# A change to a kernel

A Trainium2 kernel in Tile for eight cores. Each change is traced through the code before it is run; then its result is given, and at the end why.

## The inputs

From the reference program:

~~~python
D_MODEL = 1024
BATCH = 1
SEQ = 2048
DEPTH = 1
HEAD_DIM = 64
MIX_WIDTH = D_MODEL
N_MIXERS = 4
HEADS_PER_MIXER = MIX_WIDTH // (N_MIXERS * HEAD_DIM)
GROUP_WIDTH = HEADS_PER_MIXER * HEAD_DIM
N_HEADS_TOTAL = N_MIXERS * HEADS_PER_MIXER
QUERY_BLOCK = 128
NUM_BUCKETS = 32
REL_MAX_DIST = 2048
DILATED_CONFIGS = ((128, 1), (512, 4), (2048, 16))
SWA_WINDOW = 128
SWA_KV_HEADS = HEADS_PER_MIXER // 2
DIFF_QK_DIM = HEAD_DIM // 2
CMP_LEN = 32
CMP_STRIDE = 16
CMP_HIDDEN = 256
SLC_BLOCK = 64
SLC_TOPK = 16
NSA_WINDOW = 512
NSA_BRANCHES = 3
RMS_EPS = 1e-6
NEG_INF = -1e30
FORCE_SELECT = 1e9
TINY = 1e-30
PROJ_SIZES = (
    GROUP_WIDTH, GROUP_WIDTH, GROUP_WIDTH,
    GROUP_WIDTH, SWA_KV_HEADS * HEAD_DIM, SWA_KV_HEADS * HEAD_DIM,
    GROUP_WIDTH, GROUP_WIDTH, GROUP_WIDTH,
    GROUP_WIDTH, HEAD_DIM, HEAD_DIM, HEAD_DIM, HEAD_DIM, HEAD_DIM, HEAD_DIM,
    HEADS_PER_MIXER * NSA_BRANCHES,
    MIX_WIDTH,
)
PROJ_WIDTH = sum(PROJ_SIZES)
def setup_float32(seed: int = 0) -> dict:
    key = jax.random.key(0)
    ks = jax.random.split(key, 15)
    nrm = lambda k, shape, sc: sc * jax.random.normal(k, shape, jnp.float32)
    return {
        'x': nrm(ks[0], (BATCH, SEQ, D_MODEL), 1.0),
        'rel_bias_table': nrm(ks[1], (NUM_BUCKETS, N_HEADS_TOTAL), 0.5),
        'norm_w': 1.0 + nrm(ks[2], (DEPTH, D_MODEL), 0.02),
        'w_in': nrm(ks[3], (DEPTH, D_MODEL, PROJ_WIDTH), D_MODEL ** -0.5),
        'w_out': nrm(ks[4], (DEPTH, MIX_WIDTH, D_MODEL), MIX_WIDTH ** -0.5),
        'qk_gain': 1.0 + nrm(ks[5], (DEPTH, 8, HEAD_DIM), 0.02),
        'qk_gain_diff': 1.0 + nrm(ks[6], (DEPTH, 2, DIFF_QK_DIM), 0.02),
        'attn_sinks': nrm(ks[7], (DEPTH, HEADS_PER_MIXER), 1.0),
        'diff_lambda': nrm(ks[8], (DEPTH, 4, DIFF_QK_DIM), 0.1),
        'diff_subln': 1.0 + nrm(ks[9], (DEPTH, HEAD_DIM), 0.02),
        'cmp_pos': nrm(ks[10], (DEPTH, 2, CMP_LEN, HEAD_DIM), 0.02),
        'cmp_w1': nrm(ks[11], (DEPTH, 2, CMP_LEN * HEAD_DIM, CMP_HIDDEN), (CMP_LEN * HEAD_DIM) ** -0.5),
        'cmp_b1': nrm(ks[12], (DEPTH, 2, CMP_HIDDEN), 0.02),
        'cmp_w2': nrm(ks[13], (DEPTH, 2, CMP_HIDDEN, HEAD_DIM), CMP_HIDDEN ** -0.5),
        'cmp_b2': nrm(ks[14], (DEPTH, 2, HEAD_DIM), 0.02),
    }
def setup_float32(seed=0):
    import zlib
    import numpy as np
    out = dict(_drawn_inputs(seed))
    spreads = {}
    factors = {'norm_w': 5.385,
     'qk_gain': 8.0,
     'qk_gain_diff': 8.0,
     'attn_sinks': 8.0,
     'diff_lambda': 4.771,
     'diff_subln': 8.0,
     'cmp_pos': 8.0,
     'cmp_b1': 8.0,
     'cmp_b2': 8.0}
    for name, (base, spread) in spreads.items():
        noise = np.random.default_rng([zlib.crc32(name.encode()), seed]).standard_normal(out[name].shape)
        drawn = base * np.exp(spread * noise) if base else spread * noise
        out[name] = __import__('jax').numpy.asarray(drawn.astype(out[name].dtype))
    for name, factor in factors.items():
        out[name] = (out[name] * factor).astype(out[name].dtype)
    return out
def setup_inputs():
    return {k: jnp.asarray(v).astype(jnp.bfloat16) for k, v in setup_float32(0).items()}
~~~

## The kernel

This version passes the check below. Parts that the changes do not touch are left out, as marked.

~~~python
import math
import ml_dtypes
import numpy as np
import concourse.bass as bass
from concourse import mybir
F32 = mybir.dt.float32
BF = mybir.dt.bfloat16
FH = mybir.dt.float16
OP = mybir.AluOpType
AF = mybir.ActivationFunctionType
AX = mybir.AxisListType
RG = [list(range(8))]
NEG = -1e30
EPS = 1e-6
DBG = {}
def input_shard_spec():
    return {}
def _bucket(d):
    n = np.maximum(d, 0)
    nf = np.maximum(n, 1).astype(np.float32)
    large = 16 + (np.log(nf / np.float32(16)) / np.float32(math.log(128.0)) * np.float32(16)).astype(np.int32)
    large = np.minimum(large, 31)
    return np.where(n < 16, n, large)
def _onehot_main():
    z = np.arange(1152)
    d = np.concatenate([2 * (1023 - z), 2 * (1023 - z) + 1])
    oh = np.zeros((38, 2304), np.float32)
    oh[_bucket(d), np.arange(2304)] = 1.0
    oh[32] = np.where(d < 0, NEG, 0)
    oh[33] = np.where(d > 127, NEG, 0)
    oh[34] = np.where(d > 511, NEG, 0)
    w = (d <= 128).astype(int) + ((d % 4 == 0) & (d <= 512)) + ((d % 16 == 0) & (d <= 2048))
    oh[35] = np.where((w == 0) & (d >= 0), NEG, 0)
    lw = np.log(np.maximum(w, 1)).astype(np.float32)
    hi = lw.astype(ml_dtypes.bfloat16).astype(np.float32)
    oh[36] = hi
    oh[37] = lw - hi
    return oh.astype(ml_dtypes.bfloat16)
def _onehot_cmp():
    oh = np.zeros((33, 16, 256), np.float32)
    for rr in range(16):
        k = 125 - np.arange(256)
        d = 16 * k + (16 - rr)
        oh[_bucket(d), rr, np.arange(256)] = 1.0
        oh[32, rr] = np.where(d < 0, NEG, 0)
    return oh.reshape(33, 4096).astype(ml_dtypes.bfloat16)
def _perms():
    I = np.eye(128)
    pk = np.zeros((128, 128))
    ps = np.zeros((128, 128))
# ... lines 51 to 60 left out
def kernel(tc, ins, outs):
    nc = tc.nc
    x, w_in, w_out = ins["x"], ins["w_in"], ins["w_out"]
    out = outs[0]
    pid = nc.partition_id()
    hd = pid // 2
    par = pid % 2
    V, S, G, T, SY = nc.vector, nc.scalar, nc.gpsimd, nc.tensor, nc.sync
    def dbg(name, ap, dtype):
        if name in DBG:
            t = nc.dram_tensor(name, [int(s) for s in ap.shape], dtype)
            SY.dma_start(out=t[tuple(slice(None) for _ in ap.shape)], in_=ap)
    c_oh = nc.inline_tensor(_onehot_main(), name="c_oh")
    c_ohc = nc.inline_tensor(_onehot_cmp(), name="c_ohc")
# ... lines 75 to 82 left out
    eb[np.arange(1024) // 32, np.arange(1024)] = 1
    c_e = nc.inline_tensor(eb.astype(ml_dtypes.bfloat16), name="c_e")
    u = np.arange(64) - 32
    strip = np.zeros((128, 2, 64), np.float32)
# ... lines 87 to 92 left out
    tie = np.stack([1 + (32 - jj) * 2.0**-21, (33 - jj) * 1e-36]).astype(np.float32)
    c_tie = nc.inline_tensor(tie, name="c_tie")
    sel2 = np.zeros((128, 2))
    sel2[33, 0] = 1
    sel2[32, 1] = 1
    c_sel2 = nc.inline_tensor(sel2.astype(ml_dtypes.bfloat16), name="c_sel2")
    vd32 = nc.dram_tensor("vd32", [2304], F32)
    vdb = nc.dram_tensor("vdb", [5, 2304], BF)
    vdc = nc.dram_tensor("vdc", [4, 4096], BF)
    from contextlib import ExitStack
    es = ExitStack()
    cp = es.enter_context(tc.sbuf_pool(name="const", bufs=1))
    ap_ = es.enter_context(tc.sbuf_pool(name="arena", bufs=1))
    pbig = es.enter_context(tc.psum_pool(name="pbig", bufs=2))
    ppt = es.enter_context(tc.psum_pool(name="ppt", bufs=2))
    psm = es.enter_context(tc.psum_pool(name="psm", bufs=2))
    def big():
        return pbig.tile([128, 1024], F32, name="big")
    def ptt():
        return ppt.tile([128, 1024], FH, name="ptt")
    def sml():
        return psm.tile([128, 512], F32, name="sml")
    K = 1024
    R0 = 0
    R1 = R0 + 40 * K
    R2 = R1 + 16 * K
    R3 = R2 + 13 * K
    R4 = R3 + 16 * K
    R5 = R4 + 16 * K
    R6 = R5 + 13 * K
    R7 = R6 + 8 * K + 128
    class Reg:
        def __init__(self, base):
            self.o = base
        def __call__(self, name, shape, dtype, bufs=1):
            n = int(np.prod(shape[1:])) * (4 if dtype == F32 else 2)
            n = (n + 31) // 32 * 32
            t = ap_.tile(shape, dtype, name=name, bufs=bufs, offset=self.o)
            self.o += n * bufs
            return t
    class Ring:
        def __init__(self, reg, name, shape, dtype, bufs):
            self.a = (name, shape, dtype, bufs, reg.o)
            n = int(np.prod(shape[1:])) * (4 if dtype == F32 else 2)
            reg.o += (n + 31) // 32 * 32 * bufs
        def __call__(self):
            name, shape, dtype, bufs, o = self.a
            return ap_.tile(shape, dtype, name=name, bufs=bufs, offset=o)
    perm = cp.tile([128, 6, 128], FH, name="perm")
    permb = cp.tile([128, 128], BF, name="permb")
    RCV = cp.tile([128, 16, 512], FH, name="RCV")
    RCVD = cp.tile([128, 16, 256], FH, name="RCVD")
    RM = cp.tile([128, 16, 64], BF, name="RM")
    BA = cp.tile([128, 768], F32, name="BA")
    BAn = cp.tile([128, 4, 2, 64], F32, name="BAn")
    BB = cp.tile([128, 3, 2, 64], BF, name="BB")
    BC = cp.tile([128, 16, 2, 64], BF, name="BC")
    BD = cp.tile([128, 16, 2, 64], BF, name="BD")
    BW = cp.tile([128, 6, 2, 64], BF, name="BW")
    E = cp.tile([128, 1024], BF, name="E")
    sg = cp.tile([128, 4, 2, 2, 128], FH, name="sg")
    OCT = cp.tile([128, 2, 4, 128], FH, name="OCT")
    sel2t = cp.tile([128, 2], BF, name="sel2t")
    lam = cp.tile([128, 1], F32, name="lam")
    sinkc = cp.tile([128, 1], F32, name="sinkc")
    nsink = cp.tile([128, 1], F32, name="nsink")
    gC = cp.tile([128, 1], F32, name="gC")
    gm = cp.tile([128, 6], F32, name="gm")
    CF = cp.tile([128, 8, 2], F32, name="CF")
    epst = cp.tile([128, 1], F32, name="epst")
    mhalf = cp.tile([128, 1], F32, name="mhalf")
    Id = perm[:, 0, :]
    Pk = perm[:, 1, :]
    Pks = perm[:, 2, :]
    Rev = perm[:, 3, :]
    Pc = perm[:, 4, :]
    r7 = Reg(R7)
    r7x = Reg(R7)
    xt = []
    for hf in range(2):
        t = r7x(f"xt{hf}", [128, 1024], BF)
        SY.dma_start(out=t[:], in_=x[0, bass.ds(pid * 128 + hf * 1024, 128), :])
        xt.append(t)
    r7.o = r7x.o
    S.dma_start(out=perm[:], in_=c_perm[:, :].rearrange("p (a b) -> p a b", a=6))
    xT = r7("xT", [128, 8, 256], FH)
    SD = [Reg(R7 + 1280 * i)(f"SD{i}", [128, 10, 64], FH) for i in range(2)]
    wv = w_in[0].rearrange("(k d) c -> d k c", d=128)
    WT = {}
    def loadw(reg, c0, c1):
        t = reg(f"W{c0}", [128, 8, c1 - c0], BF)
        SY.dma_start(out=t[:], in_=wv[:, :, c0:c1])
        WT[c0] = t
    r0 = Reg(R0)
    loadw(Reg(R4), 2048, 2700)
    loadw(r0, 1280, 2048)
    loadw(r0, 0, 768)
    loadw(r0, 768, 1280)
    V.memset(epst[:], EPS)
    V.memset(mhalf[:], -0.5)
    nw = cp.tile([128, 8], BF, name="nw")
    S.dma_start(out=nw[:], in_=ins["norm_w"][0, :].rearrange("(k d) -> d k", d=128), allow_slow_non_contiguous=True)
    r1 = Reg(R1)
    oh = r1("oh", [38, 2304], BF)
    vbb = r1("vbb", [5, 2304], BF)
    r2 = Reg(r1.o)
    ohc = r2("ohc", [33, 4096], BF)
    vb32 = r2("vb32", [1, 2304], F32)
    vcb = Reg(R1)("vcb", [4, 4096], BF)
    tab = cp.tile([38, 9], BF, name="tab")
    S.dma_start(out=oh[:], in_=c_oh[:, :])
    S.dma_start(out=tab[32:38, :], in_=c_ext[:, :])
    rbt = ins["rel_bias_table"]
    SY.dma_start(out=tab[0:32, 0:4], in_=bass.AP(tensor=rbt[:, :].tensor, offset=hd, ap=[[16, 32], [4, 4]]), allow_slow_non_contiguous=True)
    S.dma_start(out=tab[0:32, 5:9], in_=rbt[:, 12:16], allow_slow_non_contiguous=True)
    S.dma_start(out=ohc[:], in_=c_ohc[:, :])
    V.tensor_copy(out=tab[0:32, 4:5], in_=tab[0:32, 3:4])
    qg = ins["qk_gain"]
    g11 = cp.tile([11, 128], BF, name="g11")
    S.dma_start(out=g11[0:8, :].rearrange("a (b c) -> a b c", b=2), in_=bass.AP(tensor=qg[0].tensor, offset=0, ap=[[64, 8], [0, 2], [1, 64]]))
    S.dma_start(out=g11[8:10, :].rearrange("a (b c) -> a b c", b=4), in_=bass.AP(tensor=ins["qk_gain_diff"][0].tensor, offset=0, ap=[[32, 2], [0, 4], [1, 32]]))
    S.dma_start(out=g11[10:11, :].rearrange("a (b c) -> a b c", b=2), in_=bass.AP(tensor=ins["diff_subln"][:, :].tensor, offset=0, ap=[[64, 1], [0, 2], [1, 64]]))
    posr = cp.tile([32, 2, 64], BF, name="posr")
    S.dma_start(out=posr[:], in_=ins["cmp_pos"][0].rearrange("k l d -> l k d"))
    dl = cp.tile([128, 4, 32], BF, name="dl")
    S.dma_start(out=dl[:], in_=ins["diff_lambda"][0].rearrange("a b -> (a b)").partition_broadcast(128).rearrange("p (a b) -> p a b", a=4))
    sk_b = cp.tile([128, 1], BF, name="sk_b")
    SY.dma_start(out=sk_b[:], in_=ins["attn_sinks"][0, bass.ds(hd, 1)].partition_broadcast(128), allow_slow_non_contiguous=True)
    S.dma_start(out=sel2t[:], in_=c_sel2[:, :])
    G.memset(E[:], 0.0)
    S.dma_start(out=E[0:32, :], in_=c_e[:, :])
    tiet = cp.tile([128, 2, 32], F32, name="tiet")
    S.dma_start(out=tiet[:], in_=c_tie[:, :].rearrange("a b -> (a b)").partition_broadcast(128).rearrange("p (a b) -> p a b", a=2))
    b1 = r7("b1", [128, 512], BF)
    S.dma_start(out=b1[:], in_=ins["cmp_b1"][0].rearrange("a b -> (a b)").partition_broadcast(128))
    b2 = r7("b2", [128, 128], BF)
    S.dma_start(out=b2[:], in_=ins["cmp_b2"][0].rearrange("a b -> (a b)").partition_broadcast(128))
    osq = r7.o
    sqr = Ring(r7, "sq", [128, 640], F32, 2)
    small = es.enter_context(tc.sbuf_pool(name="small", bufs=2))
    def rstd(dst, ss, inv):
        S.activation(dst, ss, AF.Ln, bias=epst[:], scale=inv)
        S.activation(dst, dst, AF.Exp, scale=-0.5)
    nwf = cp.tile([128, 8], F32, name="nwf")
    V.tensor_copy(out=nwf[:], in_=nw[:])
    for hf in range(2):
        junk = big()
        ss = small.tile([128, 1], F32, name="xss")
        S.activation(junk[:], xt[hf][:], AF.Square, accum_out=ss[:])
        rs = small.tile([128, 1], F32, name="xrs")
        rstd(rs[:], ss[:], 1.0 / 1024)
        dg = small.tile([128, 128], FH, name="dg")
        V.tensor_scalar_mul(dg[:], Id, rs[:])
        pt = big()
        for k in range(8):
            T.matmul(pt[:, k * 128 : (k + 1) * 128], lhsT=xt[hf][:, k * 128 : (k + 1) * 128], rhs=dg[:], start=True, stop=True)
        V.tensor_tensor(
            out=xT[:, :, hf * 128 : (hf + 1) * 128],
            in0=pt[:].rearrange("p (k t) -> p k t", k=8),
            in1=nwf[:].unsqueeze(2).broadcast_to([128, 8, 128]),
            op=OP.mult,
        )
    dbg("d_xT", xT[:], FH)
    gps = sml()
    T.matmul(gps[:, 0:11], lhsT=g11[:], rhs=perm[0:11, 0, 0:11], start=True, stop=True)
    T.matmul(gps[:, 64:96], lhsT=posr[:].rearrange("p a b -> p (a b)"), rhs=perm[0:32, 0, 0:32], start=True, stop=True)
    gains = cp.tile([128, 11], F32, name="gains")
    posT = cp.tile([128, 2, 16], F32, name="posT")
    V.tensor_copy(out=gains[:], in_=gps[:, 0:11])
    V.tensor_copy(out=posT[:].rearrange("p a b -> p (a b)"), in_=gps[:, 64:96])
    G.tensor_tensor(out=gm[:, 0:2], in0=gains[:, 0:4:2], in1=gains[:, 1:4:2], op=OP.mult)
    G.tensor_tensor(out=gm[:, 2:5], in0=gains[:, 5:8], in1=gains[:, 4:5].broadcast_to([128, 3]), op=OP.mult)
    G.tensor_tensor(out=gm[:, 5:6], in0=gains[:, 8:9], in1=gains[:, 9:10], op=OP.mult)
    G.tensor_scalar_mul(gm[:, 0:5], gm[:, 0:5], 0.125)
    G.tensor_scalar_mul(gm[:, 5:6], gm[:, 5:6], 32.0**-0.5)
    G.memset(gC[:], 1.0)
    G.tensor_scalar_mul(gC[0:64, :], gains[0:64, 10:11], 1.0 - (0.8 - 0.6 * math.exp(0.0)))
    dlp = cp.tile([128, 2, 32], F32, name="dlp")
    V.tensor_tensor(out=dlp[:], in0=dl[:, 0::2, :], in1=dl[:, 1::2, :], op=OP.mult)
    dls = cp.tile([128, 2], F32, name="dls")
    V.tensor_reduce(out=dls[:], in_=dlp[:], axis=AX.X, op=OP.add)
    dle = cp.tile([128, 2], F32, name="dle")
    S.activation(dle[:], dls[:], AF.Exp)
    G.tensor_tensor(out=lam[:], in0=dle[:, 1:2], in1=dle[:, 0:1], op=OP.subtract)
    G.tensor_scalar(out=lam[:], in0=lam[:], scalar1=1.0, scalar2=-(0.8 - 0.6 * math.exp(0.0)), op0=OP.mult, op1=OP.add)
    G.tensor_copy(out=sinkc[:], in_=sk_b[:])
    G.tensor_scalar_mul(nsink[:], sk_b[:], -1.0)
    for a in range(3):
        ps = big()
        n = min(1024, 2304 - a * 1024)
        for b in range(0, n, 512):
            nn = min(512, n - b)
            T.matmul(ps[0:5, b : b + nn], lhsT=tab[:, 0:5], rhs=oh[:, a * 1024 + b : a * 1024 + b + nn], start=True, stop=True)
        S.copy(out=vbb[:, a * 1024 : a * 1024 + n], in_=ps[0:5, 0:n])
        V.tensor_copy(out=vb32[:, a * 1024 : a * 1024 + n], in_=ps[0:1, 0:n])
    SY.dma_start(out=vd32[:].unsqueeze(0), in_=vb32[:])
    SY.dma_start(out=vdb[:, :], in_=vbb[:])
    for a in range(4):
        ps = big()
        for b in range(2):
            T.matmul(ps[0:4, b * 512 : b * 512 + 512], lhsT=tab[0:33, 5:9], rhs=ohc[:, a * 1024 + b * 512 : a * 1024 + b * 512 + 512], start=True, stop=True)
        S.copy(out=vcb[:, a * 1024 : (a + 1) * 1024], in_=ps[0:4, :])
    SY.dma_start(out=vdc[:, :], in_=vcb[:])
    vdt, vbt, vct = vd32[:].tensor, vdb[:, :].tensor, vdc[:, :].tensor
    def toep(t, off, n):
        return bass.AP(tensor=t, offset=off, ap=[[1, 128], [1, n]])
    oth = 1152 + (1 - par)
    r2 = Reg(R2)
    BCt = r2("BCt", [128, 2, 1024], BF)
    BDt = r2("BDt", [128, 2, 1024], BF)
    BWt = r2("BWt", [128, 2, 384], BF)
    BBt = r2("BBt", [128, 2, 192], BF)
    evn = par * 1152
    odd = (1 - par) * 1153
    SY.dma_start(out=BA[:], in_=toep(vdt, 0, 768))
    gv = lambda ap: ap.rearrange("p (g j) -> p g j", j=64)
    SY.dma_start(out=BAn[:, :, 0, :], in_=bass.AP(tensor=vdt, offset=768, ap=[[1, 128], [64, 4], [1, 64]]))
    SY.dma_start(out=BAn[:, :, 1, :], in_=bass.AP(tensor=vdt, offset=oth + 768, ap=[[1, 128], [64, 4], [1, 64]]))
    SY.dma_start(out=BBt[:, 0, :], in_=toep(vbt, 2304 + 832, 192))
    SY.dma_start(out=BBt[:, 1, :], in_=toep(vbt, oth + (2304 + 832), 192))
    for t, row, lo, n in ((BCt, 2, 0, 1024), (BWt, 4, 640, 384), (BDt, 3, 0, 1024)):
        SY.dma_start(out=t[:, 0, :], in_=toep(vbt, evn + row * 2304 + lo, n))
        SY.dma_start(out=t[:, 1, :], in_=toep(vbt, odd + row * 2304 + lo, n))
    for t, tt in ((BB, BBt), (BC, BCt), (BW, BWt), (BD, BDt)):
        V.tensor_copy(out=t[:].rearrange("p g o j -> p o g j"), in_=tt[:].rearrange("p o (g j) -> p o g j", j=64))
    r5 = Reg(R5)
    ST = [r5(f"ST{hf}", [128, 4, 10, 64], FH) for hf in range(2)]
    gat = cp.tile([128, 2, 12], FH, name="gat")
    def proj(hf, c0, c1):
        ps = big()
        for b in range(c0, c1, 512):
            nn = min(512, c1 - b)
            for k in range(8):
                T.matmul(ps[:, b - c0 : b - c0 + nn], lhsT=xT[:, k, hf * 128 : (hf + 1) * 128], rhs=WT[c0][:, k, b - c0 : b - c0 + nn], start=(k == 0), stop=(k == 7))
        return ps
    def rms(src, nb, w):
        sq = sqr()
        sv = sq[:, 0 : nb * w]
        S.activation(sv, src, AF.Square)
        ss = small.tile([128, 16], F32, name="ss")
        V.tensor_reduce(out=ss[:, 0:nb], in_=sv.rearrange("p (n w) -> p n w", w=w), axis=AX.X, op=OP.add)
        rs = small.tile([128, 16], F32, name="rs")
        rstd(rs[:, 0:nb], ss[:, 0:nb], 1.0 / w)
        return rs
    osk = r7.o
    SKN = r7("SKN", [128, 2, 2, 128], FH)
    SKD = r7("SKD", [128, 2, 256], FH)
    qn = r7("qn", [128, 2, 2, 128], FH)
    RKV = Reg(R6)("RKV", [128, 4112], FH)
    G.memset(RKV[:, 4096:4112], 0.0)
    for hf in range(2):
        ps = proj(hf, 2048, 2700)
        st, sd = ST[hf], SD[hf]
        rs = rms(ps[:, 0:640], 10, 64)
        S.copy(out=sd[:, 4:6, :], in_=ps[:, 256:384].rearrange("p (h d) -> p h d", h=2))
        kvv = ps[:, 384:640].rearrange("p (a k d) -> p a k d", a=2, k=2)
        S.copy(out=sd[:, 8:10, :], in_=kvv[:, :, 1, :])
        V.tensor_tensor(out=sd[:, 6:8, :], in0=kvv[:, :, 0, :], in1=rs[:, 6:10:2].unsqueeze(2).broadcast_to([128, 2, 64]), op=OP.mult)
        V.tensor_tensor(out=sd[:, 0:4, :], in0=ps[:, 0:256].rearrange("p (h d) -> p h d", h=4), in1=rs[:, 0:4].unsqueeze(2).broadcast_to([128, 4, 64]), op=OP.mult)
        G.tensor_copy(out=st[:, :, 5, :], in_=sd[:, 0:4, :])
        th = small.tile([128, 12], F32, name="th")
# ... lines 354 to 359 left out
        pt = ptt()
        T.transpose(pt[:, 0:128], sdf[:, 256:384], Id)
        T.transpose(pt[:, 128:256], sdf[:, 384:512], Pk)
        for a in range(2):
            T.transpose(pt[:, 256 + a * 128 : 384 + a * 128], sdf[:, a * 128 : a * 128 + 128], Rev)
        pv = sml()
        T.matmul(pv[:, 0:128], lhsT=Pk, rhs=sdf[:, 512:640], start=True, stop=True)
        for uu in range(2):
            V.tensor_tensor(
                out=SKN[:, uu, hf, :].rearrange("p (e l) -> p e l", l=16),
                in0=pt[:, 0:128].rearrange("p (e l) -> p e l", l=16),
                in1=posT[:, uu, :].unsqueeze(1).broadcast_to([128, 8, 16]),
                op=OP.add,
            )
        S.copy(out=SKD[:, hf, 0:128], in_=pt[:, 128:256])
        S.copy(out=SKD[:, hf, 128:256], in_=pv[:, 0:128])
        V.tensor_scalar_mul(qn[:, hf, :, :], pt[:, 256:512].rearrange("p (a t) -> p a t", a=2), gm[:, 2:3])
    RK4 = RKV[:, 0:4096].rearrange("p (t r c) -> p t r c", t=4, r=8)
# ... lines 378 to 384 left out
    SND = Reg(R1)("SND", [128, 8, 2, 512], FH)
    for hf in range(2):
        st = ST[hf]
        ps = proj(hf, 1280, 2048)
        rs = rms(ps[:, 0:512], 16, 32)
        for a, slot in ((0, 4), (1, 2)):
            V.tensor_tensor(
                out=st[:, :, slot, :].rearrange("p h (c d) -> p h c d", c=2),
                in0=ps[:, a * 256 : a * 256 + 256].rearrange("p (h c d) -> p h c d", h=4, c=2),
                in1=rs[:, a * 8 : a * 8 + 8].rearrange("p (h c) -> p h c", c=2).unsqueeze(3).broadcast_to([128, 4, 2, 32]),
                op=OP.mult,
            )
        S.copy(out=st[:, :, 9, :], in_=ps[:, 512:768].rearrange("p (h d) -> p h d", h=4))
        ps = proj(hf, 0, 768)
        qk = ps[:, 0:512].rearrange("p (n d) -> p n d", n=8)
        rs = rms(ps[:, 0:512], 8, 64)
        V.tensor_tensor(
            out=st[:, :, 3::-3, :].rearrange("p h a d -> p a h d"),
            in0=ps[:, 0:512].rearrange("p (a h d) -> p a h d", a=2, h=4),
            in1=rs[:, 0:8].rearrange("p (a h) -> p a h", a=2).unsqueeze(3).broadcast_to([128, 2, 4, 64]),
            op=OP.mult,
        )
        S.copy(out=st[:, :, 7, :], in_=ps[:, 512:768].rearrange("p (h d) -> p h d", h=4))
        ps = proj(hf, 768, 1280)
        qk = ps[:, 0:384].rearrange("p (n d) -> p n d", n=6)
        rs = rms(ps[:, 0:384], 6, 64)
        V.tensor_tensor(out=st[:, :, 6, :], in0=qk[:, 0:4, :], in1=rs[:, 0:4].unsqueeze(2).broadcast_to([128, 4, 64]), op=OP.mult)
        for a in range(2):
            V.tensor_tensor(out=st[:, a::2, 1, :], in0=qk[:, 4:6, :], in1=rs[:, 4:6].unsqueeze(2).broadcast_to([128, 2, 64]), op=OP.mult)
        for a in range(2):
            S.copy(out=st[:, a::2, 8, :], in_=ps[:, 384:512].rearrange("p (h d) -> p h d", h=2))
        sf = [st[:, h].rearrange("p a b -> p (a b)") for h in range(4)]
        sn = SND[:, :, hf, :]
        p1 = ptt()
        for h in range(4):
            for p, pp in ((0, Pk), (1, Pks)):
                T.transpose(p1[:, (2 * h + p) * 128 : (2 * h + p + 1) * 128], sf[h][:, 0:128], pp)
        S.copy(out=sn[:, :, 0:128], in_=p1[:].rearrange("p (s c) -> p s c", s=8))
        p2 = ptt()
        for h in range(4):
            T.transpose(p2[:, h * 128 : h * 128 + 128], sf[h][:, 128:256], Pk)
        for h in range(4):
            T.transpose(p2[:, 512 + h * 128 : 640 + h * 128], sf[h][:, 256:384], Pk)
        V.tensor_copy(out=sn[0:64, :, 320:448].rearrange("p (h q) c -> p h q c", q=2), in_=p2[0:64, 0:512].rearrange("p (h c) -> p h c", h=4).unsqueeze(2).broadcast_to([64, 4, 2, 128]))
        S.copy(out=sn[64:128, :, 320:384], in_=p2[64:128, 0:512].rearrange("p (s c) -> p s c", s=8))
        S.copy(out=sn[:, :, 448:512], in_=p2[:, 512:1024].rearrange("p (s c) -> p s c", s=8))
        p3 = ptt()
        for h in range(4):
            T.transpose(p3[:, h * 128 : h * 128 + 128], sf[h][:, 320:448], Pk)
        S.copy(out=sn[64:128, :, 384:448], in_=p3[64:128, 0:512].rearrange("p (s c) -> p s c", s=8))
        pv = big()
        for p, pp in ((0, Pk), (1, Pks)):
            T.matmul(pv[:, p * 512 : p * 512 + 512], lhsT=pp, rhs=st[:, :, 7:9, :], start=True, stop=True)
        V.tensor_copy(out=sn[:, :, 128:256].rearrange("p (h q) c -> p q h c", q=2), in_=pv[:].rearrange("p (q h c) -> p q h c", q=2, h=4))
        pc = sml()
        T.matmul(pc[:, 0:256], lhsT=Pk, rhs=st[:, :, 9, :], start=True, stop=True)
        V.tensor_copy(out=sn[:, :, 256:320].rearrange("p (h q) c -> p h q c", q=2), in_=pc[:, 0:256].rearrange("p (h c) -> p h c", h=4).unsqueeze(2).broadcast_to([128, 4, 2, 64]))
        with tc.collective(replica_groups=RG, shared_outs=[RCV[:, hf * 8 : hf * 8 + 8, :]], sems=1) as cc:
            inc = cc.remote_dma_broadcast_einops(RCV[:, hf * 8 : hf * 8 + 8, :], sn, remote_sem=cc.sems[0], rearrange="R p S c -> S p R c")
            cc.wait_inc(cc.sems[0], inc, acquire=[RCV[:, hf * 8 : hf * 8 + 8, :]])
    dbg("d_RCV", RCV[:], FH)
    r3 = Reg(R3)
    W1 = r3("W1", [128, 32, 256], BF)
    for kv in range(2):
        SY.dma_start(out=W1[kv * 64 : kv * 64 + 64, :, :], in_=ins["cmp_w1"][0, kv].rearrange("(l d) f -> d l f", d=64))
    W2 = r7("W2", [128, 2, 2, 64], BF)
    SY.dma_start(out=W2[:], in_=ins["cmp_w2"][0].rearrange("k (a d) f -> d k a f", a=2))
    BCm = r7("BCm", [128, 2, 4, 128], BF)
    for hf in range(2):
        for tp in range(8):
            SY.dma_start(
                out=BCm[tp * 16 : tp * 16 + 16, hf, :, :],
                in_=bass.AP(tensor=vct, offset=pid * -8 + (120 - 64 * hf + tp), ap=[[256, 16], [4096, 4], [1, 128]]),
            )
    G.memset(BCm[:, :, :, 127:128], NEG)
    MM = cp.tile([128, 2, 2, 32], F32, name="MM")
    ct = c_strip[:, :, :].tensor
    for hf in range(2):
        SY.dma_start(out=MM[:, hf, :, :], in_=bass.AP(tensor=ct, offset=pid * -2 + (32 - 16 * hf), ap=[[128, 128], [64, 2], [1, 32]]))
    tmpm = cp.tile([128, 2, 32], F32, name="tmpm")
    tb = lambda a: tiet[:, a, :].unsqueeze(1).broadcast_to([128, 2, 32])
    G.tensor_tensor(out=tmpm[:], in0=MM[:, :, 0, :], in1=tb(1), op=OP.mult)
    G.tensor_tensor(out=MM[:, :, 1, :], in0=MM[:, :, 1, :], in1=tmpm[:], op=OP.add)
    G.tensor_tensor(out=MM[:, :, 0, :], in0=MM[:, :, 0, :], in1=tb(0), op=OP.mult)
    G.memset(MM[:, :, 0, 0:1], 0.0)
    G.memset(MM[:, :, 1, 0:1], 1e9)
    rc = Reg(R5)
    phk, phv = sml(), sml()
    for kv, ph in ((0, phk), (1, phv)):
        lo = 64 * kv
# ... lines 475 to 479 left out
    for kv, ph in ((0, phk), (1, phv)):
        V.tensor_tensor(out=hb[:, kv * 256 : kv * 256 + 256], in0=ph[:, 0:256], in1=b1[:, kv * 256 : kv * 256 + 256], op=OP.add)
    hg = rc("hg", [128, 512], FH)
    h2 = rc("h2", [128, 512], F32)
    S.activation(h2[:], hb[:], AF.Square)
    V.tensor_scalar(out=h2[:], in0=h2[:], scalar1=0.044715, scalar2=1.0, op0=OP.mult, op1=OP.add)
    V.tensor_tensor(out=h2[:], in0=h2[:], in1=hb[:], op=OP.mult)
    V.tensor_scalar_max(h2[:], h2[:], -50.0)
    S.activation(h2[:], h2[:], AF.Exp, scale=-2.0 * math.sqrt(2.0 / math.pi))
    V.tensor_scalar_add(h2[:], h2[:], 1.0)
    V.reciprocal(h2[:], h2[:])
    V.tensor_tensor(out=hg[:], in0=h2[:], in1=hb[:], op=OP.mult)
    pt = ptt()
    for a in range(4):
        T.transpose(pt[:, a * 128 : a * 128 + 128], hg[:, a * 128 : a * 128 + 128], Id)
    HT = rc("HT", [128, 4, 128], FH)
    V.tensor_copy(out=HT[:], in_=pt[:, 0:512].rearrange("p (a t) -> p a t", a=4))
    pk2 = sml()
    for kv in range(2):
        for a in range(2):
            T.matmul(pk2[:, kv * 64 : kv * 64 + 64], lhsT=HT[:, kv * 2 + a, :], rhs=W2[:, kv, a, :], start=(a == 0), stop=(a == 1))
    kcf = rc("kcf", [128, 128], F32)
    V.tensor_tensor(out=kcf[:], in0=pk2[:, 0:128], in1=b2[:], op=OP.add)
    vcn = rc("vcn", [128, 64], FH)
    G.tensor_copy(out=vcn[:], in_=kcf[:, 64:128])
    kss = cp.tile([128, 1], F32, name="kss")
    kj = rc("kj", [128, 64], F32)
    S.activation(kj[:], kcf[:, 0:64], AF.Square, accum_out=kss[:])
    krs = cp.tile([128, 1], F32, name="krs")
    rstd(krs[:], kss[:], 1.0 / 64)
    kcn = rc("kcn", [128, 2, 64], FH)
    V.tensor_scalar_mul(kcn[:], kcf[:, 0:64].unsqueeze(1).broadcast_to([128, 2, 64]), krs[:])
    pt = ptt()
    T.transpose(pt[:, 0:128], kcn[:].rearrange("p a b -> p (a b)"), Id)
    KC = cp.tile([128, 2, 128], FH, name="KC")
    G.memset(KC[:], 0.0)
    V.tensor_copy(out=KC[0:64, 0, :], in_=pt[0:64, 0:128])
    V.tensor_copy(out=KC[64:128, 1, :], in_=pt[64:128, 0:128])
    dbg("d_KC", KC[:], FH)
    dbg("d_vcn", vcn[:], FH)
    SM = Reg(osk)("SM", [128, 8, 2, 64], BF)
    G.memset(SM[:], 0.0)
    G.tensor_copy(out=permb[:], in_=perm[:, 5, :])
    rsc = Ring(rc, "sc", [128, 4, 128], F32, 1)
    rpg = Ring(rc, "cpg", [128, 4, 128], FH, 1)
    rpgT = Ring(rc, "pgT", [128, 4, 128], FH, 1)
    rocz = Ring(rc, "ocz", [128, 4, 2, 64], FH, 1)
    rimp = Ring(rc, "impc", [128, 128], F32, 1)
    assert rc.o <= R6, rc.o - R6
    for hf in range(2):
        gps = sml()
        T.matmul(gps[:, 0:12], lhsT=Rev, rhs=gat[:, hf, :], start=True, stop=True)
        grv = small.tile([128, 4, 3], F32, name="grv")
        V.tensor_copy(out=grv[:].rearrange("p a b -> p (a b)"), in_=gps[:, 0:12])
        sp = sml()
        for h in range(4):
            T.matmul(sp[:, h * 128 : h * 128 + 128], lhsT=qn[:, hf, h // 2, :], rhs=KC[:, h % 2, :], start=True, stop=True)
        sc = rsc()
        mm = small.tile([128, 4], F32, name="cmm")
        den = small.tile([128, 4], F32, name="cden")
        for h in range(4):
            V.tensor_tensor_reduce(out=sc[:, h, :], in0=sp[:, h * 128 : h * 128 + 128], in1=BCm[:, hf, h, :], scale=-1.0, scalar=1e29, op0=OP.add, op1=OP.min, accum_out=mm[:, h : h + 1])
            S.activation(sc[:, h, :], sc[:, h, :], AF.Exp, bias=mm[:, h : h + 1], scale=-1.0, accum_out=den[:, h : h + 1])
        V.tensor_scalar_max(den[:], den[:], 1e-30)
        rd = small.tile([128, 4], F32, name="crd")
        V.reciprocal(rd[:], den[:])
        rg = small.tile([128, 4], F32, name="crg")
        V.tensor_tensor(out=rg[:], in0=rd[:], in1=grv[:, :, 0], op=OP.mult)
        pg = rpg()
        imp = rimp()
        for h in range(4):
            if h == 0:
                V.tensor_scalar_mul(imp[:], sc[:, h, :], rd[:, h : h + 1])
            else:
                V.scalar_tensor_tensor(out=imp[:], in0=sc[:, h, :], scalar=rd[:, h : h + 1], in1=imp[:], op0=OP.mult, op1=OP.add)
        G.tensor_tensor(out=pg[:], in0=sc[:], in1=rg[:].unsqueeze(2).broadcast_to([128, 4, 128]), op=OP.mult)
        ib = small.tile([128, 32], F32, name="ib")
        V.tensor_reduce(out=ib[:], in_=imp[:].rearrange("p (j c) -> p j c", c=4), axis=AX.X, op=OP.add)
        V.tensor_tensor(out=ib[:, 1:32], in0=ib[:, 1:32], in1=imp[:, 3:124:4], op=OP.add)
        V.tensor_tensor(out=ib[:], in0=ib[:], in1=MM[:, hf, 0, :], op=OP.mult)
        V.tensor_tensor(out=ib[:], in0=ib[:], in1=MM[:, hf, 1, :], op=OP.add)
        m8 = small.tile([128, 8], F32, name="m8")
        V.max(m8[:], ib[:])
        ib2 = small.tile([128, 32], F32, name="ib2")
        V.match_replace(ib2[:], m8[:], ib[:], -3e38)
        m8b = small.tile([128, 8], F32, name="m8b")
        V.max(m8b[:], ib2[:])
        sel = small.tile([128, 32], F32, name="sel")
        V.tensor_scalar(out=sel[:], in0=ib[:], scalar1=m8b[:, 7:8], scalar2=None, op0=OP.is_ge)
        smst = small.tile([128, 4, 34], BF, name="smst")
        V.tensor_scalar(
            out=smst[:, :, 0:32], in0=sel[:].unsqueeze(1).broadcast_to([128, 4, 32]), scalar1=-NEG, scalar2=NEG, op0=OP.mult, op1=OP.add
        )
        V.tensor_copy(out=smst[:, :, 32:34], in_=grv[:, :, 1:3])
        pm = sml()
        for h in range(4):
            T.matmul(pm[0:34, h * 128 : h * 128 + 128], lhsT=smst[:, h, :], rhs=permb[:], start=True, stop=True)
        V.tensor_copy(out=SM[0:34, :, hf, :], in_=pm[0:34, :].rearrange("p (s j) -> p s j", s=8))
        with tc.collective(replica_groups=RG, shared_outs=[RM[:, hf * 8 : hf * 8 + 8, :]], sems=1) as cc:
# ... lines 579 to 581 left out
        for h in range(4):
            T.transpose(pt[:, h * 128 : h * 128 + 128], pg[:, h, :], Id)
        pgT = rpgT()
        S.copy(out=pgT[:], in_=pt[:, 0:512].rearrange("p (a t) -> p a t", a=4))
        po = sml()
        for h in range(4):
            T.matmul(po[:, h * 64 : h * 64 + 64], lhsT=pgT[:, h, :], rhs=vcn[:], start=True, stop=True)
        ocz = rocz()
        G.memset(ocz[:, :, 0, :], 0.0)
        S.copy(out=ocz[:, :, 1, :], in_=po[:, 0:256].rearrange("p (a t) -> p a t", a=4))
        pt = ptt()
        for h in range(4):
            T.transpose(pt[:, h * 128 : h * 128 + 128], ocz[:, h].rearrange("p a b -> p (a b)"), Pc)
        S.copy(out=OCT[:, hf, :, :], in_=pt[:, 0:512].rearrange("p (a t) -> p a t", a=4))
    dbg("d_RM", RM[:], BF)
    dbg("d_OCT", OCT[:], FH)
    loadw(Reg(R4), 2700, 3724)
    rg1 = Reg(R1)
    rth = Ring(rg1, "th2", [128, 512], F32, 2)
    rsgt = Ring(rg1, "sgt", [128, 4, 2, 2, 64], FH, 2)
    for f in range(2):
        sgt = rsgt()
        for blk in range(2):
            ps = sml()
            for k in range(8):
                T.matmul(ps[:], lhsT=xT[:, k, f * 128 : f * 128 + 128], rhs=WT[2700][:, k, blk * 512 : blk * 512 + 512], start=(k == 0), stop=(k == 7))
            th2 = rth()
            S.activation(th2[:], ps[:], AF.Tanh, scale=0.5)
            for m in range(2):
                hv = lambda ap: ap[:, m * 256 : m * 256 + 256].rearrange("p (h d) -> p h d", h=4)
                V.scalar_tensor_tensor(out=sgt[:, :, blk, m, :], in0=hv(th2), scalar=1.0, in1=hv(ps), op0=OP.add, op1=OP.mult)
        pt = ptt()
        for h in range(4):
            for blk in range(2):
                T.transpose(pt[:, (h * 2 + blk) * 128 : (h * 2 + blk + 1) * 128], sgt[:, h, blk].rearrange("p m d -> p (m d)"), Pk)
        S.copy(out=sg[:, :, :, f, :], in_=pt[:].rearrange("p (h b c) -> p h b c", h=4, b=2))
    dbg("d_sg", sg[:], FH)
    rq = Reg(R2)
    qA, qB, qC1, qC2, qDs, qDw = [rq(n, [128, 8, 2, 64], FH) for n in ("qA", "qB", "qC1", "qC2", "qDs", "qDw")]
    assert rq.o <= R3
    rg_ = Reg(osq)
    MG = rg_("MG", [128, 8, 2, 64], BF)
    VFA = rg_("VFA", [128, 6, 64], FH)
    WO = Reg(R3)("WO", [128, 4, 2, 1024], BF)
    rx = Reg(R7)
    xr = [rx(f"xr{i}", [128, 1024], BF) for i in range(2)]
    for t, lo, hi in ((qA, 64, 128), (qB, 0, 64), (qC1, 32, 128), (qC2, 0, 128), (qDs, 64, 128), (qDw, 0, 64)):
        G.memset(t[:] if hi - lo != 64 else t[lo:hi], 0.0)
    RQ = RCV[:].rearrange("p (i two) c -> p i two c", two=2)
    for hf in range(2):
# ... lines 632 to 643 left out
        VS_ = RCV[:, hf * 8 : hf * 8 + 2 * nk, 128:192].rearrange("p (k two) c -> p k two c", two=2)
        G.tensor_copy(out=VFA[0:64, hf * 4 : hf * 4 + nk, :], in_=VS_[0:64, :, 0, :])
        G.tensor_copy(out=VFA[64:128, hf * 4 : hf * 4 + nk, :], in_=VS_[0:64, :, 1, :])
    for hf in range(2):
        iv = slice(hf * 4, hf * 4 + 4)
        G.tensor_copy(out=MG[:, iv], in_=RM[:].rearrange("p (i two) c -> p i two c", two=2)[:, iv, ::-1, :])
# ... lines 650 to 652 left out
        V.tensor_copy(out=CF[:, iv, :], in_=pgt[:, 0:8].rearrange("p (i a) -> p i a", a=2))
# ... lines 654 to 670 left out
    def attn(i, qt, pieces, vt, init, osl, dsl, mask=None):
        Sb, P, PT = rSb(), rP(), rPT()
        mx = small.tile([128, 4], F32, name="mx", bufs=4)
# ... lines 674 to 702 left out
    E3 = E[:].rearrange("p (g j) -> p g j", g=16)
    def span(R, c0, ga, gb, bias, b0, masked=False):
        res = []
        for g0 in range(ga, gb, 8):
            g1 = min(gb, g0 + 8)
            mms = []
            for g in range(g0, g1, 4):
                ge = min(g1, g + 4)
                mr = E3[:, g:ge, :].unsqueeze(2).broadcast_to([128, ge - g, 2, 64]) if masked else None
                mms.append(((g - g0) * 128, (ge - g) * 128, R[:, g:ge, c0 : c0 + 128], mr))
            bb = bias[:, b0 + g0 - ga : b0 + g1 - ga].rearrange("p g o j -> p (g o j)")
            res.append((mms, (g1 - g0) * 128, bb))
        return res
    rr = Reg(R6)
    OR = [rr(f"OR{hf}", [128, 8, 2, 64], FH) for hf in range(2)]
    SO = [rr(f"SO{hf}", [128, 8, 2, 64], FH) for hf in range(2)]
    OUTG = [Reg(R4)("OUTG0", [128, 8, 1024], BF), Reg(R1)("OUTG1", [128, 8, 1024], BF)]
    held = {}
    def main(i):
        OPs = sml()[:, 0:320].rearrange("p (a b) -> p a b", a=5)
        dn = small.tile([128, 5], F32, name="dn")
# ... lines 724 to 734 left out
        esk = small.tile([128, 1], F32, name="esk")
# ... lines 736 to 740 left out
        G.tensor_tensor(out=dn[:, 1:2], in0=dn[:, 1:2], in1=esk[:], op=OP.add)
        rf = small.tile([128, 5], F32, name="rf")
        V.reciprocal(rf[:], dn[:])
        On = small.tile([128, 3, 64], F32, name="On", bufs=5)
        O16 = small.tile([128, 4, 64], FH, name="O16", bufs=5)
        V.tensor_tensor(out=On[:], in0=OPs[:, 2:5, :], in1=rf[:, 2:5].unsqueeze(2).broadcast_to([128, 3, 64]), op=OP.mult)
        V.tensor_tensor(out=O16[:, 0:2, :], in0=OPs[:, 0:2, :], in1=rf[:, 0:2].unsqueeze(2).broadcast_to([128, 2, 64]), op=OP.mult)
        oc = small.tile([128, 64], F32, name="oc")
        V.scalar_tensor_tensor(out=oc[:], in0=On[:, 1, :], scalar=lam[:], in1=On[:, 0, :], op0=OP.mult, op1=OP.add)
        ocj = small.tile([128, 64], F32, name="ocj")
        oss = small.tile([128, 1], F32, name="oss")
        S.activation(ocj[:], oc[:], AF.Square, accum_out=oss[:])
        ors = small.tile([128, 1], F32, name="ors")
        G.tensor_scalar(out=ors[:], in0=oss[:], scalar1=1.0 / 64, scalar2=EPS, op0=OP.mult, op1=OP.add)
        G.tensor_tensor(out=ors[:], in0=ors[:], in1=mhalf[:], op=OP.pow)
        G.tensor_scalar_mul(O16[:, 2, :], oc[:], ors[:])
        held[i] = (On, O16)
    def sel(i):
        On, O16 = held[i]
        OPs = sml()[:, 0:64]
        dn = small.tile([128, 1], F32, name="dns")
        attn(i, qDs, span(RCVD, 0, 0, 2 * i + 2, BD, 14 - 2 * i, True), [RCVD[:, g, 128:192] for g in range(2 * i + 2)], 1e29, OPs, dn[:], mask=MG[:, i].rearrange("p a b -> p (a b)"))
        rf = small.tile([128, 1], F32, name="rfs")
        V.reciprocal(rf[:], dn[:])
        G.tensor_tensor(out=rf[:], in0=rf[:], in1=CF[:, i, 1:2], op=OP.mult)
        ow = small.tile([128, 64], F32, name="ow")
        G.tensor_scalar_mul(ow[:], On[:, 2, :], CF[:, i, 0:1])
        V.scalar_tensor_tensor(out=O16[:, 3, :], in0=OPs, scalar=rf[:], in1=ow[:], op0=OP.mult, op1=OP.add)
# ... lines 769 to 772 left out
        S.copy(out=SO[hf][:, r : r + 2, 0, :], in_=pt[:, 0:128].rearrange("p (r j) -> p r j", r=2))
        V.tensor_scalar_mul(SO[hf][:, r : r + 2, 1, :], pt[:, 128:256].rearrange("p (r j) -> p r j", r=2), gC[:])
    def exch_o(hf):
        with tc.collective(replica_groups=RG, shared_outs=[OR[hf][:]], sems=1) as cc:
            inc = cc.remote_dma_broadcast_einops(
                OR[hf][:].rearrange("p r a b -> p r (a b)"), SO[hf][:].rearrange("p r a b -> p r (a b)"), remote_sem=cc.sems[0], rearrange="R p S c -> S p R c"
            )
            cc.wait_inc(cc.sems[0], inc, acquire=[OR[hf][:]])
        dbg(f"d_OR{hf}", OR[hf][:], FH)
# ... lines 782 to 792 left out
        ps = big()
# ... lines 794 to 821 left out
~~~

## The check

Each version is built for the chip and then run in the instruction-level simulator with its race detector on. The run must end, and the outputs must be finite and agree with the reference within bounds. A version can fail by a data race, a semaphore race, a deadlock, NaN or inf, wrong values, a read of memory that it has not written, or a refusal by the build. The simulator fills memory that was never written with NaN and refuses most reads of bytes that still belong to an earlier tile. Tile gives a tile its slot at its first write; tiles of one tag take their slots in the order in which the code first writes them, while other ready work may be reordered; a deadlock over slots is found when the kernel is built.

## Change 1, to the kernel above

~~~diff
--- before.py
+++ after.py
@@ -166,6 +166,7 @@
     Pks = perm[:, 2, :]
     Rev = perm[:, 3, :]
     Pc = perm[:, 4, :]
+    r1 = Reg(R1)
     r7 = Reg(R7)
     r7x = Reg(R7)
     xt = []
@@ -174,6 +175,7 @@
         SY.dma_start(out=t[:], in_=x[0, bass.ds(pid * 128 + hf * 1024, 128), :])
         xt.append(t)
     r7.o = r7x.o
+    S.preload_act_table_set("natural_log_exp_and_others")
     S.dma_start(out=perm[:], in_=c_perm[:, :].rearrange("p (a b) -> p a b", a=6))
     xT = r7("xT", [128, 8, 256], FH)
     SD = [Reg(R7 + 1280 * i)(f"SD{i}", [128, 10, 64], FH) for i in range(2)]
@@ -190,15 +192,11 @@
     loadw(r0, 768, 1280)
     V.memset(epst[:], EPS)
     V.memset(mhalf[:], -0.5)
-    nw = cp.tile([128, 8], BF, name="nw")
+    nw = r1("nw", [128, 8], BF)
     S.dma_start(out=nw[:], in_=ins["norm_w"][0, :].rearrange("(k d) -> d k", d=128), allow_slow_non_contiguous=True)
-    r1 = Reg(R1)
     oh = r1("oh", [38, 2304], BF)
-    vbb = r1("vbb", [5, 2304], BF)
     r2 = Reg(r1.o)
     ohc = r2("ohc", [33, 4096], BF)
-    vb32 = r2("vb32", [1, 2304], F32)
-    vcb = Reg(R1)("vcb", [4, 4096], BF)
     tab = cp.tile([38, 9], BF, name="tab")
     S.dma_start(out=oh[:], in_=c_oh[:, :])
     S.dma_start(out=tab[32:38, :], in_=c_ext[:, :])
@@ -208,25 +206,25 @@
     S.dma_start(out=ohc[:], in_=c_ohc[:, :])
     V.tensor_copy(out=tab[0:32, 4:5], in_=tab[0:32, 3:4])
     qg = ins["qk_gain"]
-    g11 = cp.tile([11, 128], BF, name="g11")
-    S.dma_start(out=g11[0:8, :].rearrange("a (b c) -> a b c", b=2), in_=bass.AP(tensor=qg[0].tensor, offset=0, ap=[[64, 8], [0, 2], [1, 64]]))
-    S.dma_start(out=g11[8:10, :].rearrange("a (b c) -> a b c", b=4), in_=bass.AP(tensor=ins["qk_gain_diff"][0].tensor, offset=0, ap=[[32, 2], [0, 4], [1, 32]]))
-    S.dma_start(out=g11[10:11, :].rearrange("a (b c) -> a b c", b=2), in_=bass.AP(tensor=ins["diff_subln"][:, :].tensor, offset=0, ap=[[64, 1], [0, 2], [1, 64]]))
-    posr = cp.tile([32, 2, 64], BF, name="posr")
-    S.dma_start(out=posr[:], in_=ins["cmp_pos"][0].rearrange("k l d -> l k d"))
-    dl = cp.tile([128, 4, 32], BF, name="dl")
-    S.dma_start(out=dl[:], in_=ins["diff_lambda"][0].rearrange("a b -> (a b)").partition_broadcast(128).rearrange("p (a b) -> p a b", a=4))
+    g11 = r1("g11", [11, 128], BF)
+    G.dma_start(out=g11[0:8, :].rearrange("a (b c) -> a b c", b=2), in_=bass.AP(tensor=qg[0].tensor, offset=0, ap=[[64, 8], [0, 2], [1, 64]]))
+    G.dma_start(out=g11[8:10, :].rearrange("a (b c) -> a b c", b=4), in_=bass.AP(tensor=ins["qk_gain_diff"][0].tensor, offset=0, ap=[[32, 2], [0, 4], [1, 32]]))
+    G.dma_start(out=g11[10:11, :].rearrange("a (b c) -> a b c", b=2), in_=bass.AP(tensor=ins["diff_subln"][:, :].tensor, offset=0, ap=[[64, 1], [0, 2], [1, 64]]))
+    posr = r1("posr", [32, 2, 64], BF)
+    G.dma_start(out=posr[:], in_=ins["cmp_pos"][0].rearrange("k l d -> l k d"))
+    dl = r1("dl", [128, 4, 32], BF)
+    G.dma_start(out=dl[:], in_=ins["diff_lambda"][0].rearrange("a b -> (a b)").partition_broadcast(128).rearrange("p (a b) -> p a b", a=4))
     sk_b = cp.tile([128, 1], BF, name="sk_b")
     SY.dma_start(out=sk_b[:], in_=ins["attn_sinks"][0, bass.ds(hd, 1)].partition_broadcast(128), allow_slow_non_contiguous=True)
-    S.dma_start(out=sel2t[:], in_=c_sel2[:, :])
+    G.dma_start(out=sel2t[:], in_=c_sel2[:, :])
     G.memset(E[:], 0.0)
-    S.dma_start(out=E[0:32, :], in_=c_e[:, :])
+    G.dma_start(out=E[0:32, :], in_=c_e[:, :])
     tiet = cp.tile([128, 2, 32], F32, name="tiet")
-    S.dma_start(out=tiet[:], in_=c_tie[:, :].rearrange("a b -> (a b)").partition_broadcast(128).rearrange("p (a b) -> p a b", a=2))
+    G.dma_start(out=tiet[:], in_=c_tie[:, :].rearrange("a b -> (a b)").partition_broadcast(128).rearrange("p (a b) -> p a b", a=2))
     b1 = r7("b1", [128, 512], BF)
-    S.dma_start(out=b1[:], in_=ins["cmp_b1"][0].rearrange("a b -> (a b)").partition_broadcast(128))
+    G.dma_start(out=b1[:], in_=ins["cmp_b1"][0].rearrange("a b -> (a b)").partition_broadcast(128))
     b2 = r7("b2", [128, 128], BF)
-    S.dma_start(out=b2[:], in_=ins["cmp_b2"][0].rearrange("a b -> (a b)").partition_broadcast(128))
+    G.dma_start(out=b2[:], in_=ins["cmp_b2"][0].rearrange("a b -> (a b)").partition_broadcast(128))
     osq = r7.o
     sqr = Ring(r7, "sq", [128, 640], F32, 2)
     small = es.enter_context(tc.sbuf_pool(name="small", bufs=2))
@@ -267,32 +265,44 @@
     G.tensor_scalar_mul(gm[:, 5:6], gm[:, 5:6], 32.0**-0.5)
     G.memset(gC[:], 1.0)
     G.tensor_scalar_mul(gC[0:64, :], gains[0:64, 10:11], 1.0 - (0.8 - 0.6 * math.exp(0.0)))
-    dlp = cp.tile([128, 2, 32], F32, name="dlp")
+    dlp = r1("dlp", [128, 2, 32], F32)
     V.tensor_tensor(out=dlp[:], in0=dl[:, 0::2, :], in1=dl[:, 1::2, :], op=OP.mult)
-    dls = cp.tile([128, 2], F32, name="dls")
+    dls = r1("dls", [128, 2], F32)
     V.tensor_reduce(out=dls[:], in_=dlp[:], axis=AX.X, op=OP.add)
-    dle = cp.tile([128, 2], F32, name="dle")
+    dle = r1("dle", [128, 2], F32)
     S.activation(dle[:], dls[:], AF.Exp)
     G.tensor_tensor(out=lam[:], in0=dle[:, 1:2], in1=dle[:, 0:1], op=OP.subtract)
     G.tensor_scalar(out=lam[:], in0=lam[:], scalar1=1.0, scalar2=-(0.8 - 0.6 * math.exp(0.0)), op0=OP.mult, op1=OP.add)
     G.tensor_copy(out=sinkc[:], in_=sk_b[:])
     G.tensor_scalar_mul(nsink[:], sk_b[:], -1.0)
-    for a in range(3):
-        ps = big()
-        n = min(1024, 2304 - a * 1024)
-        for b in range(0, n, 512):
-            nn = min(512, n - b)
-            T.matmul(ps[0:5, b : b + nn], lhsT=tab[:, 0:5], rhs=oh[:, a * 1024 + b : a * 1024 + b + nn], start=True, stop=True)
-        S.copy(out=vbb[:, a * 1024 : a * 1024 + n], in_=ps[0:5, 0:n])
-        V.tensor_copy(out=vb32[:, a * 1024 : a * 1024 + n], in_=ps[0:1, 0:n])
-    SY.dma_start(out=vd32[:].unsqueeze(0), in_=vb32[:])
-    SY.dma_start(out=vdb[:, :], in_=vbb[:])
-    for a in range(4):
-        ps = big()
-        for b in range(2):
-            T.matmul(ps[0:4, b * 512 : b * 512 + 512], lhsT=tab[0:33, 5:9], rhs=ohc[:, a * 1024 + b * 512 : a * 1024 + b * 512 + 512], start=True, stop=True)
-        S.copy(out=vcb[:, a * 1024 : (a + 1) * 1024], in_=ps[0:4, :])
-    SY.dma_start(out=vdc[:, :], in_=vcb[:])
+    pv = sml()
+    for c in range(18):
+        T.matmul(pv[:, c * 5 : c * 5 + 5], lhsT=oh[:, c * 128 : c * 128 + 128], rhs=tab[:, 0:5], start=True, stop=True)
+    vall = r1("vall", [128, 5, 18], BF)
+    pvv = pv[:, 0:90].rearrange("p (c m) -> p m c", m=5)
+    V.tensor_copy(out=vall[:], in_=pvv)
+    vlo = r1("vlo", [128, 18], BF)
+    V.tensor_tensor(out=vlo[:], in0=pvv[:, 0, :], in1=vall[:, 0, :], op=OP.subtract)
+    pw = sml()
+    T.matmul(pw[0:72, 0:128], lhsT=vall[:, 1:5, :].rearrange("p m c -> p (m c)"), rhs=Id, start=True, stop=True)
+    T.matmul(pw[0:18, 128:256], lhsT=vall[:, 0, :], rhs=Id, start=True, stop=False)
+    T.matmul(pw[0:18, 128:256], lhsT=vlo[:], rhs=Id, start=False, stop=True)
+    vbb = r1("vbb", [72, 128], BF)
+    V.tensor_copy(out=vbb[:], in_=pw[0:72, 0:128])
+    vb32 = r1("vb32", [18, 128], F32)
+    V.tensor_copy(out=vb32[:], in_=pw[0:18, 128:256])
+    SY.dma_start(out=vd32[:].rearrange("(c p) -> c p", p=128), in_=vb32[:])
+    SY.dma_start(out=vdb[1:5, :].rearrange("m (c p) -> (m c) p", p=128), in_=vbb[:])
+    pv = sml()
+    for c in range(32):
+        T.matmul(pv[:, c * 4 : c * 4 + 4], lhsT=ohc[:, c * 128 : c * 128 + 128], rhs=tab[0:33, 5:9], start=True, stop=True)
+    vac = r1("vac", [128, 4, 32], BF)
+    V.tensor_copy(out=vac[:], in_=pv[:, 0:128].rearrange("p (c m) -> p m c", m=4))
+    pw = sml()
+    T.matmul(pw[:, 0:128], lhsT=vac[:].rearrange("p m c -> p (m c)"), rhs=Id, start=True, stop=True)
+    vcb = r1("vcb", [128, 128], BF)
+    V.tensor_copy(out=vcb[:], in_=pw[:, 0:128])
+    SY.dma_start(out=vdc[:, :].rearrange("m (c p) -> (m c) p", p=128), in_=vcb[:])
     vdt, vbt, vct = vd32[:].tensor, vdb[:, :].tensor, vdc[:, :].tensor
     def toep(t, off, n):
         return bass.AP(tensor=t, offset=off, ap=[[1, 128], [1, n]])
@@ -506,7 +516,8 @@
     kj = rc("kj", [128, 64], F32)
     S.activation(kj[:], kcf[:, 0:64], AF.Square, accum_out=kss[:])
     krs = cp.tile([128, 1], F32, name="krs")
-    rstd(krs[:], kss[:], 1.0 / 64)
+    G.tensor_scalar(out=krs[:], in0=kss[:], scalar1=1.0 / 64, scalar2=EPS, op0=OP.mult, op1=OP.add)
+    G.tensor_tensor(out=krs[:], in0=krs[:], in1=mhalf[:], op=OP.pow)
     kcn = rc("kcn", [128, 2, 64], FH)
     V.tensor_scalar_mul(kcn[:], kcf[:, 0:64].unsqueeze(1).broadcast_to([128, 2, 64]), krs[:])
     pt = ptt()
~~~

### Trace

1. The diff, in order.
 - `r1 = Reg(R1)` moves up, ahead of the `xt` loads.
 - `S.preload_act_table_set(...)` is added on the scalar queue.
 - `nw` moves from pool `const` to `r1`. `vbb`, `vb32` and the old `vcb` are no longer taken at this place, while `r2 = Reg(r1.o)` and `ohc = r2(...)` stay as context.
 - `g11`, `posr`, `dl` move to `r1`. Their loads, with those of `sel2t`, `E`, `tiet`, `b1`, `b2`, go from S to G.
 - `dlp`, `dls`, `dle` move to `r1`.
 - The bias rows are computed transposed: two `sml()` pairs `pv`, `pw`, and new `vall`, `vlo`, `vbb`, `vb32`, `vac`, `vcb` in `r1`; stores to `vd32`, `vdb[1:5]`, `vdc`.
 - `krs` uses G multiply/add and `pow` in place of `rstd`.

2. The preload and the early `r1`. `Reg` only holds a counter `self.o`, so moving it allocates nothing. The preload names the set with exp and ln, and has no tile operand. The Trainium skill, under ScalarE: Activation LUTs, says that set holds both functions. It costs time at most. Closed.

3. The new DMAs on G. They are plain copies, some with zero steps on the source side, which may repeat. `E[0:32, :]` is loaded after `G.memset(E[:], 0.0)` on overlapping bytes, a write-after-write on a tile that Tile tracks. No cast: `sel2t`, `E`, `b1`, `b2` are BF from BF, and `tiet` is F32 from F32. Legal.

4. Offsets in `r1`, by hand, relative to R1. `nw`: 8*2 = 16, rounded to 32, at 0..32. `oh`: 2304*2 = 4608, at 32..4640. Then `r2 = Reg(r1.o)` copies 4640 into a separate counter. `ohc`: 4096*2 = 8192, at 4640..12832, which advances `r2.o` only. `r1.o` stays 4640.

5. The following `r1` tiles therefore run: `g11` 256 bytes, 4640..4896; `posr` 256, 4896..5152; `dl` 256, 5152..5408; `dlp` 256, 5408..5664; `dls` 5664..5696; `dle` 5696..5728; `vall` 180 rounded to 192, 5728..5920; `vlo` 36 to 64, 5920..5984; `vbb` 256, to 6240; `vb32` 512, to 6752; `vac` 256, to 7008; `vcb` 256, to 7264. Every one lies inside `ohc`. In the old code `r2` was made after `vbb` had been taken from `r1`, and `r1` was not used again, so the two counters never crossed.

6. Question: are the lifetimes disjoint, as they were for the old `vcb` over `oh` and `vbb`? The old `vcb` was first written after the last read of `oh` and the store of `vbb`. Here `ohc` is written by `S.dma_start(out=ohc[:], in_=c_ohc[:, :])`, before the load of `g11` in the code, and last read by `lhsT=ohc[:, c * 128 : c * 128 + 128]` for c = 0..31, far below. In between come the first writes of `g11`, `posr`, `dl`, `dlp`, `dls`, `dle`, `vall`, `vlo`, `vbb`, `vb32`. The lifetimes overlap.

7. What the overlap does under Tile. A tile's first write to bytes held by another live tile waits for that tile's release, which depends on all its accessors. So the first write of `g11` waits for the matmuls that read `ohc`. Those write the second `pv = sml()`. The tag `sml` has two slots and its tiles are first written in code order: `gps`, `pv`, `pw`, second `pv`. The first write of `gps` is `T.matmul(gps[:, 0:11], lhsT=g11[:], ...)`, which needs `g11`. The cycle is: `g11` waits for `ohc`'s release; `ohc`'s release waits for the second `pv`; the second `pv` waits its turn after `gps`; `gps` waits for `g11`. No instruction in it can move.

8. Could another order escape it, since the `g11` load sits on the G queue, while `ohc` stands behind other DMAs on S? Suppose `g11`, `posr` and `dl` take their bytes first; `ohc` then waits for their release after `gps` and `dlp`. The next overlap that the order of `sml` meets is `vall`: `pw`, third in the tag, needs `vall`, and the second `pv`, fourth, needs `ohc`. If `ohc` is resident before `vall` is written, `vall` waits for `ohc`'s matmuls, which wait their turn behind `pw`, which waits for `vall`. An escape would need the `ohc` load, early in the code, to be put off until `vall` and `vlo` have both been written and released. Nothing printed asks for that.

9. The remaining tables, taken alone. `pv` columns c*5..c*5+5 for c = 0, 9, 17 are 0..5, 45..50, 85..90, in one 512-column bank. `pvv` reorders (c m) to m c, so `vall` is [128, 5, 18]. `vall[:, 1:5, :]` gives 72 columns, hence `pw[0:72, 0:128]`; row m*18+c matches `"m (c p) -> (m c) p"` with 18*128 = 2304. Row 0 of `vdb` is no longer written: is it read? Offsets used are 2304+832 and rows 2, 3, 4 plus `evn` or `odd`, at least 2304, so no read reaches it. Closed.

10. Precision and PSUM. `vd32` is now a bf16 high part plus a bf16 residue, summed by two matmuls, `start=True, stop=False` then `start=False`. The earlier `pw[0:72, 0:128]` group is complete before the second start; the Trainium skill, under PSUM — Partial Sum Buffer, says a start clears bits and not data, so its values stay. For -1e30 entries the residue stays finite and products with 0 are 0, so no NaN arises. The second table has 32 chunks of 4 columns, 0..128, and `vcb` has 128 rows m*32+c. Correct.

11. `krs`: G reads `kss` and `mhalf`, both SBUF, and raises mean plus EPS to -0.5, the form already used for `ors`. `mhalf` is set by V near the start. Closed.

12. Weighing. The arithmetic of the new bias rows holds. The fault is placement: `r2` starts where `r1` continues, so `g11` through `vb32` lie on `ohc` while it still waits to be read. With slots given in code order, the wait of `g11` on `ohc` and the order of `sml` close a ring, expected at the build. The forecast is a deadlock over slots.

Verdict before the run: it deadlocks (chance of passing: 5 in 100).

### Result

The version deadlocked.

~~~text
concourse.bass_interp.DeadlockException: Deadlock detected!
Tile ocz_972 (needed by I-973, InstMemset from kernel.py::601) is waiting for a slot of tag 'offset=114816 bytes=1024 bufs=1 align_bytes=32' of pool 'arena' (bufs=1); all of that tag's slots are held by ocz_893.
Tile g11_169 (needed by I-170, InstDMACopy from kernel.py::210) is waiting for a slot of tag 'offset=45600 bytes=256 bufs=1 align_bytes=32' of pool 'arena' (bufs=1); live tiles on the bytes of that tag's free slots: ohc_161.
Tile posr_173 (needed by I-174, InstDMACopy from kernel.py::214) is waiting for a slot of tag 'offset=45856 bytes=256 bufs=1 align_bytes=32' of pool 'arena' (bufs=1); live tiles on the bytes of that tag's free slots: ohc_161.
Tile dl_175 (needed by I-176, InstDMACopy from kernel.py::216) is waiting for a slot of tag 'offset=46112 bytes=256 bufs=1 align_bytes=32' of pool 'arena' (bufs=1); live tiles on the bytes of that tag's free slots: ohc_161.
Tile ptt_527 (needed by I-528, InstMatmult from kernel.py::431) is waiting for a slot of tag 'ptt' (without tag= or offset=, a tile's tag is its name) of pool 'ppt' (bufs=2); all of that tag's slots are held by ptt_387, ptt_433.
Tile WO_1065 (needed by I-1104, InstDMACopy from kernel.py::669) is waiting for a slot of tag 'offset=70656 bytes=16384 bufs=1 align_bytes=32' of pool 'arena' (bufs=1); all of that tag's slots are held by W1_679.
If the tiles on a line above must be live at the same time, raise bufs= for their tag or give some of them another tag.
If tiles on the same bytes must be live at the same time, give one of them other bytes, for example with offset= or a larger ring window.
Core 0, ins I-230, InstMatmult from kernel.py::255 deadlocked waiting for instruction I-171, InstDMACopy from kernel.py::211 to complete in instruction I-230
Core 0, ins I-230, InstMatmult from kernel.py::255 deadlocked waiting for instruction I-170, InstDMACopy from kernel.py::210 to complete in instruction I-230
[cut]
~~~

## Trying a fix

Steps 5 and 7 found it: offset 45600 of `g11_169` is R1 (40960) plus 4640, inside `ohc_161`; `posr_173` and `dl_175` follow, and I-230 waits for I-170 and I-171. The repair gives `ohc` bytes counted by `r1`.

~~~diff
--- before.py
+++ after.py
@@ -196,6 +196,5 @@
     S.dma_start(out=nw[:], in_=ins["norm_w"][0, :].rearrange("(k d) -> d k", d=128), allow_slow_non_contiguous=True)
     oh = r1("oh", [38, 2304], BF)
-    r2 = Reg(r1.o)
-    ohc = r2("ohc", [33, 4096], BF)
+    ohc = r1("ohc", [33, 4096], BF)
     tab = cp.tile([38, 9], BF, name="tab")
     S.dma_start(out=oh[:], in_=c_oh[:, :])
~~~

With `ohc` at 4640..12832 counted by `r1`, `g11` starts at 12832 and `vcb` ends at 15456, below the 16384 bytes before R2. The ring is gone, and `r2` is made anew before `BCt`. `SND` later waits only for finished readers. The waits of `ocz`, `ptt` and `WO` look like followers of the stalled matmul. What remains is a fault hidden by the deadlock, such as the rounded `vd32` or the new `krs` exceeding a bound. Chance of passing: 88 in 100.

The patched version passed the check.

The pass confirms that separate bytes for `ohc` end the deadlock, and that the hidden fault the forecast allowed for, in the rounded `vd32` or the new `krs`, did not show; the patched version was not run on a chip. The patch cures the fault for the check: the lifetimes no longer share bytes. No line of the change is given up, since the two lines replaced were ones that the change had kept, and no wait is added.

## Why change 1 failed

The rule, that a tile gets bytes only once live tiles on them are released, comes from the message. Before the change nothing had to wait on `ohc` in this way: `g11`, `posr`, `dl`, `dlp`, `dls` and `dle` were in pool `const`, `vbb` was taken before the counter was copied, `vb32` came from `r2` after `ohc`, and the old `vcb` ended at 8192, below `ohc` at 9216. `r1` was not used again.

On a chip. The build stops while the instructions are being ordered, so no program exists and nothing reaches a chip.

The trace in hindsight. The forecast was right, by the true cause. Steps 4 and 5 decided it with the offsets, and step 7 with the ring through `gps`. The printed messages show `g11` waiting for `ohc`, and I-230, the matmul into `gps`, waiting for loads of `g11`; the link from `ohc`'s readers back to `gps` rests on the rule that tiles of one tag are first written in code order. The result settles step 8's doubt: `ohc` held the bytes and `g11` waited, so the other order did not happen. Steps 9 and 10, on the transposed tables, are borne out by the patched version, which keeps those lines. The ring needs none of the left-out lines. Step 9 looked for reads of row 0 of `vdb` in the printed lines only.

To carry over. When tiles are moved onto a running offset counter, list every other counter copied from it earlier and compare byte ranges and last reads. If the original is used again while a tile of a copy such as `Reg(r1.o)` is live on the same bytes, the new tile waits for that tile's last use; this deadlocks when that last use in turn depends on the new tile, through data or through the order of a tag.
